# A change to a kernel

A Trainium2 kernel in raw Bass. Each change is traced through the code before it is run; then its result is given, and at the end why.

## The inputs

From the reference program:

~~~python
D_MODEL = 1024
BATCH = 1
SEQ = 512
DEPTH = 1
CHUNK = 64
CONV_W = D_MODEL
CONV_A_K = 3
LRU_W = D_MODEL
LRU_HEADS = 8
LRU_BW = LRU_W // LRU_HEADS
CONV_B_K = 4
LRU_C = 8.0
D_FF = 4 * D_MODEL
N_MOD = 6
N_IN = 3 * CONV_W + 2 * LRU_W + 2 * D_MODEL
EPS = 1e-6
SPLITS = (CONV_W, 2 * CONV_W, 3 * CONV_W, 3 * CONV_W + LRU_W,
          3 * CONV_W + 2 * LRU_W, 3 * CONV_W + 2 * LRU_W + D_MODEL)
kernel_name = "hybrid_shortconv_rglru_sandwich_adaln"
_drawn_inputs = setup_inputs
def setup_inputs(seed: int = 0) -> dict:
    key = jax.random.key(seed)
    ks = jax.random.split(key, 24)
    L, D = DEPTH, D_MODEL
    f32 = jnp.float32
    def nrm(k, shape, scale):
        return jax.random.normal(k, shape, f32) * scale
    u = jax.random.uniform(ks[15], (L, LRU_W), f32, 0.9, 0.999)
    return {
        "x": nrm(ks[0], (BATCH, SEQ, D), 1.0),
        "c": nrm(ks[1], (BATCH, D), 1.0),
        "w_mod": nrm(ks[2], (L, D, N_MOD * D), 0.5 * D ** -0.5),
        "b_mod": nrm(ks[3], (L, N_MOD * D), 0.02),
        "g_pre_mix": 1.0 + nrm(ks[4], (L, D), 0.02),
        "g_post_mix": 1.0 + nrm(ks[5], (L, D), 0.02),
        "w_in": nrm(ks[6], (L, D, N_IN), D ** -0.5),
        "conv_a_w": nrm(ks[7], (L, CONV_A_K, CONV_W), CONV_A_K ** -0.5),
        "conv_a_b": nrm(ks[8], (L, CONV_W), 0.02),
        "w_a_out": nrm(ks[9], (L, CONV_W, D), CONV_W ** -0.5),
        "conv_b_w": nrm(ks[10], (L, CONV_B_K, LRU_W), CONV_B_K ** -0.5),
        "conv_b_b": nrm(ks[11], (L, LRU_W), 0.02),
        "w_gate_r": nrm(ks[12], (L, LRU_HEADS, LRU_BW, LRU_BW), LRU_BW ** -0.5),
        "b_gate_r": nrm(ks[13], (L, LRU_W), 0.02),
        "w_gate_i": nrm(ks[14], (L, LRU_HEADS, LRU_BW, LRU_BW), LRU_BW ** -0.5),
        "b_gate_i": nrm(ks[16], (L, LRU_W), 0.02),
        "lru_lambda": jnp.log(u) - jnp.log1p(-u),
        "w_b_out": nrm(ks[17], (L, LRU_W, D), LRU_W ** -0.5),
        "w_o": nrm(ks[18], (L, D, D), D ** -0.5),
        "g_pre_mlp": 1.0 + nrm(ks[19], (L, D), 0.02),
        "g_post_mlp": 1.0 + nrm(ks[20], (L, D), 0.02),
        "w_mlp_up": nrm(ks[21], (L, D, D_FF), D ** -0.5),
        "w_mlp_down": nrm(ks[22], (L, D_FF, D), D_FF ** -0.5),
    }
def setup_inputs(seed=0):
    import zlib
    import numpy as np
    out = dict(_drawn_inputs(seed))
    spreads = {}
    factors = {'g_pre_mix': 5.911,
     'g_post_mix': 8.0,
     'conv_a_b': 64.0,
     'conv_b_b': 64.0,
     'b_gate_r': 200.0,
     'b_gate_i': 200.0,
     'g_pre_mlp': 28.139,
     'g_post_mlp': 104.964}
    for name, (base, spread) in spreads.items():
        noise = np.random.default_rng([zlib.crc32(name.encode()), seed]).standard_normal(out[name].shape)
        drawn = base * np.exp(spread * noise) if base else spread * noise
        out[name] = __import__('jax').numpy.asarray(drawn.astype(out[name].dtype))
    for name, factor in factors.items():
        out[name] = (out[name] * factor).astype(out[name].dtype)
    return out
~~~

## The kernel

This version passes the check below. Parts that the changes do not touch are left out, as marked.

~~~python
import concourse.bass as bass
from concourse import mybir
from contextlib import ExitStack
def hybrid_layer_kernel(nc, x, c, w_mod, b_mod, g_pre_mix, g_post_mix, w_in, conv_a_w, conv_a_b,
                        w_a_out, conv_b_w, conv_b_b, w_gate_r, b_gate_r, w_gate_i, b_gate_i,
                        lru_lambda, w_b_out, w_o, g_pre_mlp, g_post_mlp, w_mlp_up, w_mlp_down, out):
    f32 = mybir.dt.float32
    f32r = mybir.dt.float32r
    ALU = mybir.AluOpType
    ACT = mybir.ActivationFunctionType
    AX = mybir.AxisListType
    ds = bass.ds
    P = 128
    SEQ, D = x.shape[1], x.shape[2]
    NB = D // P
    TB = SEQ // P
    FB = w_mlp_up.shape[2] // P
    HALF = D // 2
# ... lines 19 to 21 left out
    RING = 4
# ... lines 23 to 35 left out
    w_in_v = w_in[0].rearrange("(k p) n -> p k n", p=P)
    w_a_v = w_a_out[0].rearrange("(k p) n -> p k n", p=P)
    w_b_v = w_b_out[0].rearrange("(k p) n -> p k n", p=P)
    w_o_v = w_o[0].rearrange("(k p) n -> p k n", p=P)
    w_up_v = w_mlp_up[0].rearrange("(k p) n -> p k n", p=P)
# ... lines 41 to 46 stand in the diff
    ctx = ExitStack()
    with ctx:
        def sem(name):
            return ctx.enter_context(nc.semaphore(name))
        def sb(name, shape, dt=f32):
            return ctx.enter_context(nc.sbuf_tensor(name, shape, dt))
        ident = sb("ident", [P, P])
        ones = sb("ones", [P, P])
# ... lines 55 to 57 left out
        mcol = sb("mcol", [P, 3 * NB])
# ... lines 59 to 67 left out
        ROW = SEQ * 4
# ... lines 69 to 73 left out
        O_XS, O_HT, O_YA, O_YB, O_RING, O_RAW, O_HM, O_MB, O_MR, O_GS = [
            base + KIB * k for k in (0, 16, 48, 80, 112, 144, 160, 176, 192, 200)]
        def at(name, shape, off, dt=f32):
            return nc.alloc_sbuf_tensor_at(name, shape, dt, offset=off)
        xs = at("xs", [P, TB, D], O_XS)
        sig_b = at("sig_b", [P, NB, SEQ], O_XS)
        ht_hi = at("ht_hi", [P, NB, SEQ], O_HT, f32r)
        ht_lo = at("ht_lo", [P, NB, SEQ], O_HT + 16 * KIB, f32r)
        wo2_hi = at("wo2_hi", [P, RING, D], O_HT, f32r)
        wo2_lo = at("wo2_lo", [P, RING, D], O_HT + 16 * KIB, f32r)
# ... lines 84 to 87 left out
        hid = at("hid", [P, FB, SEQ], O_HT)
        yb_hi = at("yb_hi", [P, NB, SEQ], O_YB, f32r)
        yb_lo = at("yb_lo", [P, NB, SEQ], O_YB + 16 * KIB, f32r)
        h2_hi = at("h2_hi", [P, 2, NB, TOK], O_YB, f32r)
        h2_lo = at("h2_lo", [P, 2, NB, TOK], O_YB + 16 * KIB, f32r)
        w_hi = at("w_hi", [P, RING, D], O_RING, f32r)
        w_lo = at("w_lo", [P, RING, D], O_RING + 16 * KIB, f32r)
        raw = at("raw", [P, RING, D], O_RAW)
# ... lines 96 to 104 stand in the diff
        sig_a = at("sig_a", [P, SEQ], O_GS + ROW)
        picked = at("picked", [P, HALF // P, P], O_GS)[:, :, :]
        M0_BUFS = 14
        mod0_raw = [at(f"mod0_raw{b}", [P, 2, 2 * P], off) for b, off in
                    enumerate([O_YB + 2 * KIB * b for b in range(12)] + [O_MR + 2 * KIB * b for b in range(2)])]
        mod0 = at("mod0", [P, 2, D], O_YB + 24 * KIB)
        vrows = at("vrows", [P, P], O_MB + 12 * KIB)
        erows = at("erows", [3 * NB, P], O_MB + 12 * KIB + 512)
        crows = at("crows", [NB, P], O_MB + 13 * KIB)
        raw0 = at("raw0", [P, NB, N_FIRST * P], O_YA)
        raw0b = at("raw0b", [P, NB, 2 * P], O_YA + 24 * KIB)
        w0_hi = at("w0_hi", [P, W0_RING, N_FIRST * P], O_XS, f32r)
        w0_lo = at("w0_lo", [P, W0_RING, N_FIRST * P], O_MB, f32r)
        xc, xc_hi, xc_lo, c_sb, ca, r_t, i_t, t_t, a_t, q_t = [
            at(nm, [P, SEQ], O_YB + ROW * k, f32r if nm in ("xc_hi", "xc_lo") else f32)
# ... lines 120 to 125 left out
        y1 = at("y1", [P, D], O_HM)
        xn2 = at("xn2", [P, D], O_HM + 4 * KIB)
        junk = at("junk", [P, D], O_HM + 12 * KIB)
        junk0 = at("junk0", [P, D], O_GS)
        relu_t = at("relu_t", [P, 2, SEQ], O_GS)
        h2f = [at("h2f0", [P, NB, TOK], O_MB + 4 * KIB), at("h2f1", [P, NB, TOK], O_MR)]
        tx = at("tx", [P, 4, NB // 2 * TOK], O_HT + 16 * KIB)
        tx_hi = [at(f"tx_hi{i}", [P, NB // 2, TOK], off, f32r)
                 for i, off in enumerate((O_HM, O_HM + 4 * KIB, O_MB, O_MB + 8 * KIB))]
        tx_lo = [at(f"tx_lo{i}", [P, NB // 2, TOK], off, f32r)
                 for i, off in enumerate((O_HM + 8 * KIB, O_HM + 12 * KIB, O_MB + 4 * KIB, O_MR))]
# ... lines 137 to 139 left out
        sums = at("sums", [P, 16, QUAD], O_YB + 8 * KIB)
# ... lines 141 to 160 left out
        ps = ctx.enter_context(nc.psum_tensor("ps", [P, 8, HALF], f32))
        B_R, B_I, B_T0, B_T1 = 4, 5, 6, 7
# ... lines 163 to 210 left out
        pool_in0 = sem("pool_in0")
# ... lines 212 to 245 left out
        xc_tap = sem("xc_tap")
# ... lines 247 to 262 left out
        c_copied = sem("c_copied")
        cv_ready = sem("cv_ready")
        ca_tap = sem("ca_tap")
        ca_conv = sem("ca_conv")
        ya_f32 = sem("ya_f32")
        ya_hi_ready = sem("ya_hi_ready")
        ya_lo_ready = sem("ya_lo_ready")
        gelu_ready = sem("gelu_ready")
        yb_f32 = sem("yb_f32")
        yb_hi_ready = sem("yb_hi_ready")
        yb_lo_ready = sem("yb_lo_ready")
        siga_ready = sem("siga_ready")
# ... lines 275 to 284 stand in the diff
        bout_scaled = sem("bout_scaled")
        m_f32 = sem("m_f32")
        m_hi_ready = sem("m_hi_ready")
        m_lo_ready = sem("m_lo_ready")
# ... lines 289 to 351 left out
        def done(n, j):
            return FIRST_DONE[n][j] if isinstance(n, int) else 4 * n + j + 1
        def gate_banks(n):
            return (1, 2) if isinstance(n, int) and n == 0 else (B_R, B_I)
# ... lines 356 to 359 left out
        def wait(eng, semaphore, count):
            if not isinstance(count, int) or count > 0:
                eng.wait_ge(semaphore, count)
        def mm3(dst, l_hi, l_lo, r_hi, r_lo, first, last, chained=False):
            nc.tensor.matmul(dst, l_hi, r_hi, start=first, stop=False, skip_group_check=chained)
# ... lines 365 to 387 left out
        def w_dn_part(upper, right, c):
            k = KHALF * upper + 2 * c
            return w_dn_v[:, k:k + 2, right * HALF:(right + 1) * HALF]
        DOWN_PART = {D_A11: (0, 0), D_A12: (1, 0), D_A22: (1, 1)}
# ... lines 392 to 397 stand in the diff
            first = {D_S1: (0, 1), D_S3: (0, 0)}
            added = {D_S1: (1, 1), D_S2: (0, 0), D_S4: (1, 0), D_S3: (0, 1)}
            before = {D_S2: D_S1, D_S4: D_S2}
            for p in SUMS:
                for c in range(CHUNKS):
                    start = w_dn_part(*first[p], c) if p in first else w_sums[SUMS.index(before[p]), c]
# ... lines 404 to 434 left out
        def _(sp_eng):
            def load_unit(u, slot, src):
                wait(sp_eng, w_lo_ready, split_count(u - RING))
# ... lines 438 to 442 left out
            def load_gates(n):
                wait(sp_eng, g_lo_ready, n)
                sp_eng.dma_start(graw[:, 0, :], w_gate_r[0, ds(n, 1)].rearrange("a p j -> p (a j)")).then_inc(graw_in, 16)
                sp_eng.dma_start(graw[:, 1, :], w_gate_i[0, ds(n, 1)].rearrange("a p j -> p (a j)")).then_inc(graw_in, 16)
# ... lines 447 to 492 left out
            def mod_and_next(n, nxt, nxt_cols):
                for j, (view, col) in enumerate(nxt_cols):
                    wait(sp_eng, mod_acc, 8 * n + 2 * j - 2)
                    sp_eng.sem_inc(loads_begun, 1)
                    sp_eng.dma_start(modraw[:, j % 2, :, :],
                                     w_mod_v[:, 2 * j:2 * j + 2, ds(2 * D + n * HALF, HALF)]).then_inc(modraw_in[j % 2], 16)
# ... lines 499 to 505 left out
            sp_eng.wait_ge(mod_acc, 8 * NB)
            sp_eng.dma_start(g_bc[:, 0, :], g_post_mix[0:1, :].to_broadcast([P, D])).then_inc(gbc_in, 16)
            sp_eng.dma_start(g_bc[:, 1, :], g_post_mlp[0:1, :].to_broadcast([P, D])).then_inc(gbc_in, 16)
# ... lines 509 to 517 left out
            def load_pair(n, b):
# ... lines 519 to 525 left out
                for i, (ks, col) in enumerate(((lower, f2), (upper, f2), (lower, f1), (upper, f1))):
                    sp_eng.dma_start(up_raw[:, b, i, :].rearrange("p (k n) -> p k n", k=NB // 2),
                                     w_up_v[:, ks, ds(col, P)]).then_inc(up_raw_in[b], 16)
# ... lines 529 to 553 left out
            for i, t in enumerate(Z_ORDER):
                for h in range(2):
                    sp_eng.wait_ge(z_out, 2 * i + h + 1)
                    sp_eng.dma_start(out_v[:, t, h * HALF:(h + 1) * HALF],
                                     xs[:, t, h * HALF:(h + 1) * HALF]).then_inc(out_done, 16)
            sp_eng.wait_ge(out_done, 16 * 2 * TB)
        @block.gpsimd
        def _(pool):
# ... lines 562 to 565 left out
            nc.gpsimd.memset(ones[:, :], 1.0).then_inc(const_ready, 1)
            nc.gpsimd.memset(eps_t[:, :], EPS).then_inc(const_ready, 1)
            def first_units_lo(k):
                pool.wait_ge(w0_hi_ready, k + 1)
                nc.gpsimd.tensor_tensor(w0_lo[:, k % W0_RING, :], raw0[:, k, :],
                                        w0_hi[:, k % W0_RING, :].bitcast(f32), ALU.subtract).then_inc(w0_lo_ready, 1)
            def input_lo(k):
                pool.wait_ge(h_hi, k + 1)
                nc.gpsimd.tensor_tensor(ht_lo[:, k, :], xnt[:, k, :], ht_hi[:, k, :].bitcast(f32), ALU.subtract).then_inc(h_lo, 1)
# ... lines 575 to 587 left out
            pieces = list(sum_pieces())
            def sum_piece(n):
                dst, start, more = pieces[n]
                wait(pool, sums_in, sums_count(n))
                pool.dma_start(dst, start).then_inc(sums_in, 16)
                pool.wait_ge(sums_in, sums_count(n) + 16)
                pool.dma_start(dst, more, accum_op=ALU.add).then_inc(sums_in, 16)
            for i in range(4):
                pool.wait_ge(unit_done, 4 * NB // 2 + 4 * i)
# ... lines 597 to 603 stand in the diff
            A = nc.scalar.activation
            def split_hi(u, slot, u_free=None):
                if u_free is None:
                    u_free = 0 if isinstance(u, int) and u < N_FIRST + RING else u - RING + 1
                wait(act, unit_done, u_free)
                act.wait_ge(raw_in[slot], raw_count(u))
                A(w_hi[:, slot, :], raw[:, slot, :], ACT.Copy).then_inc(w_hi_ready, 1)
# ... lines 611 to 615 left out
            A(c_act[:, :], ps[:, B_T0, 0:NB], ACT.Sigmoid).then_inc(sig_c, 1)
            A(ysum[:, 3 * TB - 2:3 * TB - 1], eps_t[:, 0:1], ACT.Sqrt)
            for t in range(TB):
                act.wait_ge(xr_in[t], 16)
                wait(act, x_sq, t)
                A(junk0[:, :], xs[:, t, :], ACT.Square, accum_out=stat[:, t:t + 1]).then_inc(x_sq, 1)
                act.wait_ge(x_sq, t + 1)
                A(stat[:, 4 + t:5 + t], stat[:, t:t + 1], ACT.Sqrt, scale=1.0 / D, bias=eps_t[:, 0:1]).then_inc(x_sqrt, 1)
            def first_units_hi(k):
# ... lines 625 to 627 left out
                A(w0_hi[:, k % W0_RING, :], raw0[:, k, :], ACT.Copy).then_inc(w0_hi_ready, 1)
            def modulate(k, g):
                act.wait_ge(col0_ready, col0_count(g))
                A(xnt[:, k, :], ps[:, k, :] if g == 0 else xnt[:, k, :], ACT.Identity, scale=s_mix[:, k:k + 1],
                  bias=mcol[:, k:k + 1]).then_inc(h_f32, 1)
                act.wait_ge(h_f32, k + 1)
                A(ht_hi[:, k, :], xnt[:, k, :], ACT.Copy).then_inc(h_hi, 1)
            act.wait_ge(x_tr, X_BANKS)
            for k in (4, 5, 2):
                A(xnt[:, k, :], ps[:, k, :], ACT.Copy).then_inc(xnt_ready, 1)
# ... lines 638 to 641 left out
            for k, late in X_LATE.items():
                A(xnt[:, k, :], ps[:, late, :], ACT.Copy).then_inc(xnt_ready, 1)
# ... lines 644 to 655 left out
            for i in range(2):
                A(w_hi[:, 2 + i, :].rearrange("p (k n) -> p k n", k=NB), raw0b[:, :, i * P:(i + 1) * P],
                  ACT.Copy).then_inc(w_hi_ready, 1)
            def split_gates(n):
                wait(act, gates_done, n)
                act.wait_ge(graw_in, 32 * (n + 1))
                A(g_hi[:, :, :], graw[:, :, :], ACT.Copy).then_inc(g_hi_ready, 1)
            def recurrence(n):
                act.wait_ge(gates_done, n + 1)
                bank_r, bank_i = gate_banks(n)
                A(r_t[:, :], ps[:, bank_r, :], ACT.Sigmoid, bias=cols[:, ds(C_BR + n, 1)]).then_inc(r_ready, 1)
                A(i_t[:, :], ps[:, bank_i, :], ACT.Sigmoid, bias=cols[:, ds(C_BI + n, 1)]).then_inc(i_ready, 1)
                act.wait_ge(r_ready, n + 1)
                A(t_t[:, :], r_t[:, :], ACT.Tanh, scale=k_pos[:, ds(n, 1)]).then_inc(t_ready, 1)
                A(a_t[:, :], r_t[:, :], ACT.Exp, scale=k_neg[:, ds(n, 1)]).then_inc(a_ready, 1)
# ... lines 671 to 675 left out
            def mix(n, after_xb, splits, ahead_of_ya=lambda: None):
                xb_bank = bank(n, 0)
                act.wait_ge(unit_done, done(n, 0))
                wait(act, xc_conv, 3 * n)
                A(xbp[:, KB - 1:], ps[:, xb_bank, :], ACT.Copy).then_inc(xb_copied, 1)
                wait(act, ix_ready, n)
                A(xc[:, :], ps[:, xb_bank, :], ACT.Identity, scale=cols[:, ds(C_BW + (KB - 1) * NB + n, 1)],
                  bias=cols[:, ds(C_BB + n, 1)]).then_inc(xc_tap, 1)
                first = isinstance(n, int)
                if first:
                    act.wait_ge(unit_done, done(n, 1))
                    wait(act, cv_ready, n)
                    A(c_sb[:, :], ps[:, bank(n, 1), :], ACT.Copy).then_inc(c_copied, 1)
# ... lines 689 to 691 left out
                wait(act, gates_done, n)
                act.wait_ge(xc_conv, 3 * (n + 1))
                A(xc_hi[:, :], xc[:, :], ACT.Copy).then_inc(xc_hi_ready, 1)
                split_gates(n)
                if not first:
                    act.wait_ge(unit_done, 4 * n + 2)
                    wait(act, cv_ready, n)
                    A(c_sb[:, :], ps[:, 1, :], ACT.Copy).then_inc(c_copied, 1)
                if splits[1] is not None:
                    split_hi(splits[1], splits[1] % RING if isinstance(n, int) else 1)
                act.wait_ge(cv_ready, n + 1)
                wait(act, ya_lo_ready, n)
                A(ca[:, :], cvp[:, KA - 1:], ACT.Identity, scale=cols[:, ds(C_AW + (KA - 1) * NB + n, 1)],
                  bias=cols[:, ds(C_AB + n, 1)]).then_inc(ca_tap, 1)
                if splits[2] is not None:
                    split_hi(splits[2], splits[2] % RING if isinstance(n, int) else 2)
                ahead_of_ya()
                act.wait_ge(ya_f32, n + 1)
                A(ya_hi[:, ds(n, 1), :], ca[:, None, :], ACT.Copy).then_inc(ya_hi_ready, 1)
                if splits[3] is not None:
                    split_hi(splits[3], splits[3] % RING if isinstance(n, int) else 3)
            act.wait_ge(const_ready, 6)
            act.wait_ge(sp_step, SP_STEPS + 1)
            mix(0, lambda: None, (8, None, 9, 10), lambda: recurrence(0))
            mix(1, lambda: recurrence_root(0), (None, 11, None, None))
            with act.Fori(2, NB) as n:
                split_hi(4 * n + RING, 0)
# ... lines 719 to 738 stand in the diff
                split_hi(U_GATE + 4 * n + 5, 1)
                act.wait_ge(yb_f32, n + 1)
                A(yb_hi[:, ds(n, 1), :], gel[:, None, :], ACT.Copy).then_inc(yb_hi_ready, 1)
# ... lines 742 to 761 stand in the diff
                    act.wait_ge(unit_done, U_BOUT + k + 1)
                act.wait_ge(raw_in[j], raw_count(U_WO + k))
                A((wo2_hi if k < RING else w_hi)[:, j, :], raw[:, j, :], ACT.Copy).then_inc(w_hi_ready, 1)
            for n in range(NB):
                if n in WO_FRONT:
                    w_o_hi(WO_FRONT[n])
                act.wait_ge(m_f32, n + 1)
                A(m_hi[:, n, :], hm[:, n, :], ACT.Copy).then_inc(m_hi_ready, 1)
# ... lines 770 to 774 left out
            def y_squares(t):
# ... lines 776 to 779 left out
                for h in range(2):
                    A(junk[:, h * HALF:(h + 1) * HALF], ps[:, 2 * (t % 2) + h, :], ACT.Square,
                      accum_out=ysum[:, 2 * t + h:2 * t + h + 1]).then_inc(y_sq, 1)
                    if h == 0:
                        act.wait_ge(y_sq, 3 * t + 1)
                        A(ysum[:, 2 * TB + t:2 * TB + t + 1], ysum[:, 2 * t:2 * t + 1], ACT.Identity, scale=1.0 / D,
                          bias=eps_t[:, 0:1]).then_inc(y_sq, 1)
                act.wait_ge(y_sq, 3 * t + 3)
                A(stat[:, 12:13], ysum[:, 2 * t + 1:2 * t + 2], ACT.Sqrt, scale=1.0 / D,
# ... lines 789 to 791 left out
            for t in range(TB):
# ... lines 793 to 800 left out
                A(stat[:, 13:14], stat[:, t:t + 1], ACT.Sqrt, scale=1.0 / D, bias=eps_t[:, 0:1]).then_inc(x1_sqrt, 1)
# ... lines 802 to 806 left out
                if t == 2:
                    act.wait_ge(gm_ready, 2)
                act.wait_ge(xn2_tr, t + 1)
                for k in range(NB // 2):
                    A(h2f[t // 2][:, k, t % 2 * P:(t % 2 + 1) * P], ps[:, B_R + 2 * (t % 2), k * P:(k + 1) * P], ACT.Identity,
                      scale=s_mlp[:, k:k + 1], bias=mcol[:, NB + k:NB + k + 1]).then_inc(h2_f32, 1)
                for part, semaphore in enumerate((h2_f32, h2_f32_dve)):
                    act.wait_ge(semaphore, NB // 2 * (t + 1))
                    ks = slice(part * NB // 2, (part + 1) * NB // 2)
                    cs = slice(t % 2 * P, (t % 2 + 1) * P)
                    A(h2_hi[:, t // 2, ks, cs], h2f[t // 2][:, ks, cs], ACT.Copy).then_inc(h2_hi_ready, 1)
            def conv_hidden(j):
                act.wait_ge(unit_done, U_UP + j + 1)
                wait(act, hid_ready, j - 1)
# ... lines 821 to 823 left out
            def tx_split_hi(i, count):
                act.wait_ge(tx_f32, count)
                A(tx_hi[i][:, :, :].rearrange("p k n -> p (k n)"), tx[:, i, :], ACT.Copy).then_inc(tx_hi_ready, 1)
            def op_hi_a1(n, b):
                act.wait_ge(up_raw_in[b], 64 * (n // 2 + 1) if isinstance(n, int) else 32 * (n - b + 2))
                A(wop_hi[:, OP_A11:OP_A12 + 1, :], up_raw[:, b, 2:4, :], ACT.Copy).then_inc(wop_hi_ready, 1)
            def op_hi_s21(n):
                act.wait_ge(sums_ready, 3 * n + 2)
                A(wop_hi[:, OP_S2:OP_S1 + 1, :], sums21(n), ACT.Copy).then_inc(wop_hi_ready, 1)
            def op_hi_s34(n):
                act.wait_ge(sums_ready, 3 * n + 3)
                A(wop_hi[:, OP_S3:OP_S4 + 1, :], sums34(n), ACT.Copy).then_inc(wop_hi_ready, 1)
            def op_hi_a22(n, b):
                A(wop_hi[:, OP_A22, :], up_raw[:, b, 1, :], ACT.Copy).then_inc(wop_hi_ready, 1)
            def hidden_f1(n):
# ... lines 839 to 841 left out
                A(hid[:, ds(NCONV + 2 * n, 1), :], cf[:, 0:1, :], ACT.Square).then_inc(hid_ready, 1)
            def hidden_hi(a):
# ... lines 844 to 855 left out
                A(hd_hi[:, a % 2, :, :], hid_part(upper, late, g), ACT.Copy).then_inc(hd_hi_ready, 1)
# ... lines 857 to 875 left out
            def pair(n, b, more):
                first = isinstance(n, int) and n == 0
# ... lines 878 to 974 left out
        def _(dve):
            V = nc.vector
            def f(t):
                return t.bitcast(f32)
# ... lines 979 to 1009 left out
            def accumulate(g, blocks):
                ks = GROUPS[g]
                cs = slice(ks[0] * P, (ks[-1] + 1) * P)
# ... lines 1013 to 1023 left out
            def modulation_columns(g):
# ... lines 1025 to 1027 left out
                for k in GROUPS[g]:
                    V.scalar_tensor_tensor(s_mix[:, k:k + 1], ps[:, B_T1, NB + k:NB + k + 1], cols[:, C_BC + k:C_BC + k + 1],
                                           cols[:, C_GX + k:C_GX + k + 1], ALU.add, ALU.mult).then_inc(col0_ready, 1)
            dve.wait_ge(cols_sum, 1)
            V.tensor_copy(cols[:, 0:NEARLY], ps[:, B_T0, P:P + NEARLY]).then_inc(cols_ready, 1)
            dve.wait_ge(cols_ready, 1)
            V.tensor_scalar(cols[:, C_BC:C_BC + NB], cols[:, C_BC:C_BC + NB], 1.0, None, ALU.add).then_inc(cols_ready, 1)
# ... lines 1035 to 1046 left out
            V.tensor_tensor(ht_lo[:, 0, :], xnt[:, 0, :], f(ht_hi[:, 0, :]), ALU.subtract).then_inc(h_lo, 1)
# ... lines 1048 to 1059 left out
            for i in range(2):
                dve.wait_ge(w_hi_ready, split_count(N_FIRST + i))
                V.tensor_tensor(w_lo[:, 2 + i, :].rearrange("p (k n) -> p k n", k=NB), raw0b[:, :, i * P:(i + 1) * P],
                                f(w_hi[:, 2 + i, :]).rearrange("p (k n) -> p k n", k=NB), ALU.subtract).then_inc(w_lo_ready, 1)
            def diagonal_product(src, count):
                wait(dve, diag_step, 2 * count)
                V.tensor_tensor(picked, src.rearrange("p (b j) -> p b j", j=P),
                                ident[:, None, :].to_broadcast([P, HALF // P, P]), ALU.mult).then_inc(diag_step, 1)
            def diagonal_sum(dst, count):
                dve.wait_ge(diag_step, 2 * count + 1)
                V.tensor_reduce(dst, picked, AX.X, ALU.add).then_inc(diag_step, 1)
            def recurrence_gates(n):
# ... lines 1072 to 1074 left out
                V.scalar_tensor_tensor(q_t[:, :], q_t[:, :], 1.0, t_t[:, :], ALU.add, ALU.mult).then_inc(q2_ready, 1)
            def recurrence_scan(n):
# ... lines 1077 to 1080 left out
                V.tensor_tensor_scan(hm[:, ds(n, 1), :].rearrange("p a n -> p (a n)"), a_t[:, :], i_t[:, :], 0.0, ALU.mult, ALU.add).then_inc(scan_ready, 1)
            def mix(n, after_conv, splits, ahead_of_ya=lambda: None):
                first = isinstance(n, int)
                if first:
                    dve.wait_ge(unit_done, done(n, 2))
                    dve.wait_ge(c_copied, n + 1)
                    wait(dve, ca_conv, 2 * n)
                    V.tensor_tensor(cvp[:, KA - 1:], c_sb[:, :], ps[:, bank(n, 2), :], ALU.mult).then_inc(cv_ready, 1)
                dve.wait_ge(xc_tap, n + 1)
                for k in range(KB - 1):
                    wait(dve, xc_conv, 3 * n + k)
                    V.scalar_tensor_tensor(xc[:, :], xbp[:, k:k + SEQ], cols[:, ds(C_BW + k * NB + n, 1)], xc[:, :],
                                           ALU.mult, ALU.add).then_inc(xc_conv, 1)
                after_conv()
                dve.wait_ge(xc_hi_ready, n + 1)
                wait(dve, gates_done, n)
                V.tensor_tensor(xc_lo[:, :], xc[:, :], f(xc_hi[:, :]), ALU.subtract).then_inc(xc_lo_ready, 1)
                dve.wait_ge(g_hi_ready, n + 1)
                V.tensor_tensor(g_lo[:, :, :], graw[:, :, :], f(g_hi[:, :, :]), ALU.subtract).then_inc(g_lo_ready, 1)
                if not first:
                    dve.wait_ge(unit_done, 4 * n + 3)
                    dve.wait_ge(c_copied, n + 1)
                    wait(dve, ca_tap, n)
                    V.tensor_tensor(cvp[:, KA - 1:], c_sb[:, :], ps[:, 2, :], ALU.mult).then_inc(cv_ready, 1)
                if splits[0] is not None:
                    split_lo(splits[0], splits[0] % RING)
                if splits[1] is not None:
                    split_lo(splits[1], splits[1] % RING if isinstance(n, int) else 1)
                dve.wait_ge(ca_tap, n + 1)
                for k in range(KA - 1):
                    wait(dve, ca_conv, 2 * n + k)
                    V.scalar_tensor_tensor(ca[:, :], cvp[:, k:k + SEQ], cols[:, ds(C_AW + k * NB + n, 1)], ca[:, :],
                                           ALU.mult, ALU.add).then_inc(ca_conv, 1)
                if splits[2] is not None:
                    split_lo(splits[2], splits[2] % RING if isinstance(n, int) else 2)
                dve.wait_ge(unit_done, done(n, 3))
                dve.wait_ge(ca_conv, 2 * (n + 1))
                V.tensor_tensor(ca[:, :], ca[:, :], ps[:, bank(n, 3), :], ALU.mult).then_inc(ya_f32, 1)
                ahead_of_ya()
                dve.wait_ge(ya_hi_ready, n + 1)
                V.tensor_tensor(ya_lo[:, ds(n, 1), :], ca[:, None, :], f(ya_hi[:, ds(n, 1), :]), ALU.subtract).then_inc(ya_lo_ready, 1)
                if splits[3] is not None:
                    split_lo(splits[3], splits[3] % RING if isinstance(n, int) else 3)
            mix(0, lambda: None, (8, None, 9, 10), lambda: recurrence_gates(0))
            mix(1, lambda: recurrence_scan(0), (None, 11, None, None))
            with dve.Fori(2, NB) as n:
                split_lo(4 * n + RING, 0)
                recurrence_gates(n - 1)
                mix(n, lambda: recurrence_scan(n - 1), (None,) + tuple(4 * n + RING + j for j in range(1, RING)))
# ... lines 1130 to 1140 stand in the diff
                        wait(dve, mod_acc, 8 * n + 2 * j + a)
                        V.scalar_tensor_tensor(modb[:, ds(n * HALF, HALF)], modraw[:, j % 2, a, :],
                                               c_act[:, 2 * j + a:2 * j + a + 1], modb[:, ds(n * HALF, HALF)],
                                               ALU.mult, ALU.add).then_inc(mod_acc, 1)
                mod_chunk(0)
                dve.wait_ge(gelu_ready, n + 1)
# ... lines 1147 to 1153 stand in the diff
                V.tensor_tensor(yb_lo[:, ds(n, 1), :], gel[:, None, :], f(yb_hi[:, ds(n, 1), :]), ALU.subtract).then_inc(yb_lo_ready, 1)
                mod_chunk(2)
                dve.wait_ge(unit_done, U_GATE + 4 * n + 3)
                dve.wait_ge(siga_ready, n + 1)
                V.tensor_tensor(hm[:, ds(n, 1), :], sig_a[:, None, :], ps[:, 2:3, :], ALU.mult).then_inc(m_part, 1)
# ... lines 1159 to 1189 stand in the diff
                                           ALU.add, ALU.mult).then_inc(colf_ready, 1)
                dve.wait_ge(m_hi_ready, n + 1)
                V.tensor_tensor(m_lo[:, n, :], hm[:, n, :], f(m_hi[:, n, :]), ALU.subtract).then_inc(m_lo_ready, 1)
                if n < RING:
                    split_lo(U_BOUT + n + RING, n)
                if n in WO_BACK:
                    w_o_lo(WO_BACK[n])
            def sum_13(n, b):
                dve.wait_ge(up_raw_in[b], 64 * (n // 2 + 1) if isinstance(n, int) else 32 * (n - b + 2))
                V.tensor_tensor(sums13(n), up_raw[:, b, 1:3, :],
                                up_raw[:, b, 0:1, :].to_broadcast([P, 2, QUAD]), ALU.add).then_inc(sums_ready, 1)
            def sum_2(n, b):
                dve.wait_ge(sums_ready, 3 * n + 1)
                V.tensor_tensor(sums21(n)[:, 0, :], sums21(n)[:, 1, :], up_raw[:, b, 2, :], ALU.add).then_inc(sums_ready, 1)
            def sum_4(n, b):
                dve.wait_ge(sums_ready, 3 * n + 2)
# ... lines 1206 to 1214 stand in the diff
                                    modb[:, h * HALF:(h + 1) * HALF], ALU.mult).then_inc(y_gained, 1)
                dve.wait_ge(y_sqrt, t + 1)
                V.reciprocal(stat[:, 14:15], stat[:, 12:13]).then_inc(y_rstd, 1)
                dve.wait_ge(y_rstd, t + 1)
                dve.wait_ge(y_gained, 2 * t + 2)
                dve.wait_ge(xr_in[t], 32)
                V.scalar_tensor_tensor(xs[:, t, :], y1[:, :], stat[:, 14:15], xs[:, t, :], ALU.mult, ALU.add).then_inc(x1_ready, 1)
# ... lines 1222 to 1228 left out
                wait(dve, xn2_tr, t)
# ... lines 1230 to 1237 left out
                cs = slice(t % 2 * P, (t % 2 + 1) * P)
                for k in range(NB // 2, NB):
                    V.tensor_scalar(h2f[t // 2][:, k, cs], ps[:, B_I + 2 * (t % 2), (k - NB // 2) * P:(k - NB // 2 + 1) * P],
                                    s_mlp[:, k:k + 1], mcol[:, NB + k:NB + k + 1], ALU.mult, ALU.add).then_inc(h2_f32_dve, 1)
                if t == TB - 1:
                    sum_4(0, 0)
                for part in range(2):
                    dve.wait_ge(h2_hi_ready, 2 * t + part + 1)
                    ks = slice(part * NB // 2, (part + 1) * NB // 2)
                    V.tensor_tensor(h2_lo[:, t // 2, ks, cs], h2f[t // 2][:, ks, cs], f(h2_hi[:, t // 2, ks, cs]),
                                    ALU.subtract).then_inc(h2_lo_ready, 1)
            b11, b21, b12, b22 = [h2f[half][:, part * NB // 2:(part + 1) * NB // 2, :].rearrange("p k n -> p (k n)")
                                  for half in range(2) for part in range(2)]
            def tx_split_lo(i, count):
                dve.wait_ge(tx_hi_ready, count)
                V.tensor_tensor(tx_lo[i][:, :, :].rearrange("p k n -> p (k n)"), tx[:, i, :],
                                f(tx_hi[i][:, :, :]).rearrange("p k n -> p (k n)"), ALU.subtract).then_inc(tx_lo_ready, 1)
            def op_lo_a1(n, b):
                dve.wait_ge(wop_hi_ready, SPLITS * n + 1)
                V.tensor_tensor(wop_lo[:, OP_A11:OP_A12 + 1, :], up_raw[:, b, 2:4, :], f(wop_hi[:, OP_A11:OP_A12 + 1, :]),
                                ALU.subtract).then_inc(wop_lo_ready, 1)
            def op_lo_s21(n):
                dve.wait_ge(wop_hi_ready, SPLITS * n + 2)
                V.tensor_tensor(wop_lo[:, OP_S2:OP_S1 + 1, :], sums21(n), f(wop_hi[:, OP_S2:OP_S1 + 1, :]),
                                ALU.subtract).then_inc(wop_lo_ready, 1)
            def op_lo_s34(n):
                dve.wait_ge(wop_hi_ready, SPLITS * n + 3)
                V.tensor_tensor(wop_lo[:, OP_S3:OP_S4 + 1, :], sums34(n), f(wop_hi[:, OP_S3:OP_S4 + 1, :]),
                                ALU.subtract).then_inc(wop_lo_ready, 1)
            def op_lo_a22(n, b):
                dve.wait_ge(wop_hi_ready, SPLITS * n + 4)
                V.tensor_tensor(wop_lo[:, OP_A22, :], up_raw[:, b, 1, :], f(wop_hi[:, OP_A22, :]),
                                ALU.subtract).then_inc(wop_lo_ready, 1)
            def pair(n, b, more):
# ... lines 1272 to 1281 left out
                wait(dve, cf1_relu, n)
                wait(dve, hid_ready, NCONV + 2 * n - 1)
                V.tensor_tensor(cf[:, 0, 0:TOK], p1_sb[:, :], ps[:, R3[b], 0:TOK], ALU.add).then_inc(c11_ready, 1)
# ... lines 1285 to 1289 left out
                wait(dve, cf2_relu, 2 * n)
                V.tensor_tensor(c22_sb[:, :], p5_sb[:, :], ps[:, R1[b], 0:TOK], ALU.add).then_inc(c22_ready, 1)
# ... lines 1292 to 1298 left out
                V.tensor_tensor(cf[:, 0, TOK:SEQ], u2_sb[:, :], ps[:, R2[b], 0:TOK], ALU.add).then_inc(c12_ready, 1)
            def split_lo_down(i):
                dve.wait_ge(w_hi_ready, split_count(U_DOWN + i))
                V.tensor_tensor(w_lo[:, i % RING, :], down_raw[i % RAW_SLOTS], f(w_hi[:, i % RING, :]), ALU.subtract).then_inc(w_lo_ready, 1)
            def hidden_lo(a):
                p, g = divmod(a, DGROUPS)
                dve.wait_ge(hd_hi_ready, a + 1)
                V.tensor_tensor(hd_lo[:, a % 2, :, :], hid_part(*HD_PART[p], g), f(hd_hi[:, a % 2, :, :]),
                                ALU.subtract).then_inc(hd_lo_ready, 1)
# ... lines 1308 to 1344 left out
            def z_gain(t, h, src):
                cs = slice(h * HALF, (h + 1) * HALF)
                V.tensor_tensor(y2[:, t % 2, cs], src, modb[:, 3 * D + h * HALF:3 * D + (h + 1) * HALF],
                                ALU.mult).then_inc(y_gained, 1)
            def z_rows(t, gained):
# ... lines 1350 to 1353 left out
                for h in range(2):
                    cs = slice(h * HALF, (h + 1) * HALF)
# ... lines 1356 to 1389 left out
        def _(pe):
# ... lines 1391 to 1426 left out
            nc.tensor.transpose(ps[:, B_T0, P:P + NEARLY], erows[:, :], ident[0:NEARLY, 0:NEARLY]).then_inc(cols_sum, 1)
# ... lines 1428 to 1450 left out
            for k in range(NB):
                pe.wait_ge(w0_lo_ready, k + 1)
                pe.wait_ge(h_lo, k + 1)
                for i, (j, col, n) in enumerate(FIRST_UNITS):
# ... lines 1455 to 1462 left out
                    cs = slice(col * P, (col + 1) * P)
# ... lines 1464 to 1471 left out
            def gates(n):
                pe.wait_ge(xc_lo_ready, n + 1)
                pe.wait_ge(g_lo_ready, n + 1)
                bank_r, bank_i = gate_banks(n)
                if isinstance(n, int) and n < 2:
                    pe.wait_ge(c_copied, n + 1)
                    pe.wait_ge(cv_ready, n + 1)
                else:
                    pe.wait_ge(r_ready, n)
                mm3(ps[:, bank_r, :], g_hi[:, 0, :], g_lo[:, 0, :], xc_hi[:, :], xc_lo[:, :], True, True)
                if not isinstance(n, int) or n >= 2:
                    pe.wait_ge(i_ready, n)
                mm3(ps[:, bank_i, :], g_hi[:, 1, :], g_lo[:, 1, :], xc_hi[:, :], xc_lo[:, :], True, True).then_inc(gates_done, 1)
            def mix(n):
                pe.wait_ge(xc_tap, n)
                column_unit(4 * n, 0, ht_hi, ht_lo, 0)
                gates(n - 1)
                pe.wait_ge(c_copied, n)
                column_unit(4 * n + 1, 1, ht_hi, ht_lo, 1)
                pe.wait_ge(cv_ready, n)
                column_unit(4 * n + 2, 2, ht_hi, ht_lo, 2)
                pe.wait_ge(ya_f32, n)
                column_unit(4 * n + 3, 3, ht_hi, ht_lo, 3)
            gates(0)
            column_unit(N_FIRST + 1, 3, ht_hi, ht_lo, bank(1, 3))
            pe.wait_ge(xc_tap, 1)
# ... lines 1498 to 1500 left out
            gates(1)
            pe.wait_ge(i_ready, 1)
            column_unit(10, 2, ht_hi, ht_lo, 2)
            pe.wait_ge(xc_tap, 2)
# ... lines 1505 to 1511 stand in the diff
                after_g()
                pe.wait_ge(bank_sems[1], n + before)
                column_unit(u + 1, 1, ht_hi, ht_lo, 1)
# ... lines 1515 to 1537 stand in the diff
                    column_unit(U_BOUT + RING * q + j, j, yb_hi, yb_lo, j)
            TR_AFTER = 5
            def transposes(t):
                pe.wait_ge(xn2_ready, t + 1)
                if t >= 2:
# ... lines 1543 to 1548 left out
            for t in range(TB):
# ... lines 1550 to 1554 left out
                for k in order:
# ... lines 1556 to 1559 left out
                    for h in range(2):
                        cs = slice(h * HALF, (h + 1) * HALF)
                        last = mm3(ps[:, 2 * (t % 2) + h, :], m_hi[:, k, t * P:(t + 1) * P], m_lo[:, k, t * P:(t + 1) * P],
                                   wh[:, k % RING, cs], wl[:, k % RING, cs], k == order[0], k == order[-1])
# ... lines 1564 to 1569 left out
            def up_first(j, half, halfway=lambda: None):
                pe.wait_ge(w_lo_ready, split_count(U_UP + j))
                for k in range(NB):
                    if k % (NB // 2) == 0:
                        pe.wait_ge(h2_lo_ready, 4 * half + 3 + k // (NB // 2))
# ... lines 1575 to 1590 left out
            def product(op, x_hi, x_lo, bank, opens, closes):
                for k in range(NB // 2):
                    cs = slice(k * P, (k + 1) * P)
# ... lines 1594 to 1599 left out
            def pair(n, b, more):
                first = isinstance(n, int) and n == 0
                pe.wait_ge(wop_lo_ready, SPLITS * n + 1)
                wait(pe, cf2_relu, 2 * n - 3)
# ... lines 1604 to 1606 left out
                wait(pe, c11_ready, n - 1)
# ... lines 1608 to 1613 left out
                wait(pe, c12_ready, n - 1)
# ... lines 1615 to 1628 left out
            def down(a, tb, ks):
                p, g = divmod(a, DGROUPS)
                for k in ks:
# ... lines 1632 to 1634 left out
                    cs = slice(k % 2 * HALF, (k % 2 + 1) * HALF)
# ... lines 1636 to 1683 left out
~~~

## The check

Each version is built for the chip and then run in the instruction-level simulator with its race detector on. The run must end, and the outputs must be finite and agree with the reference within bounds. A version can fail by a data race, a semaphore race, a deadlock, NaN or inf, wrong values, a read of memory that it has not written, or a refusal by the build. The simulator fills memory that was never written with NaN and refuses most reads of bytes that still belong to an earlier tile.

## Change 1, to the kernel above

~~~diff
--- before.py
+++ after.py
@@ -41,6 +41,7 @@
     w_dn_v = w_mlp_down[0].rearrange("(k p) n -> p k n", p=P)
     w_mod_v = w_mod[0].rearrange("(k p) n -> p k n", p=P)
     w_sums = nc.dram_tensor("w_dn_sums", (4, CHUNKS, P, 2, HALF), f32, kind="Internal").ap()
+    mod_row = nc.dram_tensor("mod_row", (1, 4 * D), f32, kind="Internal").ap()
     x_v = x[0].rearrange("(t p) d -> p t d", p=P)
     out_v = out[0].rearrange("(t p) d -> p t d", p=P)
     COL_B, COL_C, COL_V, COL_XB, COL_G, COL_UA, COL_UB = [j * D for j in range(7)]
@@ -96,9 +97,6 @@
         xnt = at("xnt", [P, NB, SEQ], O_HM)
         hm = at("hm", [P, NB, SEQ], O_HM)
         modb = at("modb", [P, 4 * D], O_MB)
-        modb_lo = at("modb_lo", [P, 4 * D], O_MB, f32r)
-        modb_hi = at("modb_hi", [P, HALF], O_XS + (NB - 1) * ROW, f32r)
-        modb_hi_last = at("modb_hi_last", [P, HALF], O_HT, f32r)
         modraw = at("modraw", [P, 2, 2, HALF], O_MR)
         g_bc = at("g_bc", [P, 2, D], O_MR)
         gel = at("gel", [P, SEQ], O_GS)
@@ -275,10 +273,6 @@
         m_part = sem("m_part")
         sigb_ready = sem("sigb_ready")
         mod_acc = sem("mod_acc")
-        mod_hi_ready = sem("mod_hi_ready")
-        mod_lo_ready = sem("mod_lo_ready")
-        mod_sum = sem("mod_sum")
-        mod_copied = sem("mod_copied")
         diag_step = sem("diag_step")
         colf_ready = sem("colf_ready")
         gm_ready = sem("gm_ready")
@@ -392,6 +386,10 @@
         def chunk_rows(i):
             p, c = divmod(i, CHUNKS)
             return w_sums[SUMS.index(p), c] if p in SUMS else w_dn_part(*DOWN_PART[p], c)
+        TREE = (P // 2, P // 4, P // 8, P // 16, P // 32, P // 64, P // 128)
+        MOD_PARTS = ((0, 3 * D, 6), (3 * D, 4 * D, NB))
+        def mod_count(i):
+            return 16 * (1 + (i + 1) * (len(TREE) + 2))
         def sums_count(n):
             return 32 * n
         def sum_pieces():
@@ -597,7 +595,23 @@
                 nc.gpsimd.memset(modb[:, i * D:(i + 1) * D], 0.0).then_inc(zeromb_ready, 1)
             pool.wait_ge(zeromb_ready, 4)
             pool.dma_start(modb[0:1, :], b_mod[0:1, 2 * D:6 * D]).then_inc(pool_in0, 16)
-            for n in range(len(pieces)):
+            def mod_rows(i):
+                first, end, blocks = MOD_PARTS[i]
+                cs = slice(first, end)
+                pool.wait_ge(mod_acc, 8 * blocks)
+                done = 16 * (1 + i * (len(TREE) + 2))
+                for half in TREE:
+                    pool.dma_start(modb[0:half, cs], modb[half:2 * half, cs], accum_op=ALU.add).then_inc(pool_in0, 16)
+                    done += 16
+                    pool.wait_ge(pool_in0, done)
+                pool.dma_start(mod_row[0:1, cs], modb[0:1, cs]).then_inc(pool_in0, 16)
+                pool.wait_ge(pool_in0, done + 16)
+                pool.dma_start(modb[:, cs], mod_row[0:1, cs].to_broadcast([P, end - first])).then_inc(pool_in0, 16)
+            MOD_AT = 11
+            for n in range(0, len(pieces)):
+                if n == MOD_AT:
+                    mod_rows(0)
+                    mod_rows(1)
                 sum_piece(n)
         @block.scalar
         def _(act):
@@ -719,20 +733,11 @@
                 recurrence(n - 1)
                 mix(n, lambda: recurrence_root(n - 1), (None,) + tuple(4 * n + RING + j for j in range(1, RING)))
             recurrence(NB - 1)
-            def mod_hi(n, hi):
-                A(hi[:, :], modb[:, ds(n * HALF, HALF)], ACT.Copy).then_inc(mod_hi_ready, 1)
-            def mod_columns(n):
-                A(modb[:, ds(n * HALF, HALF)], ps[:, B_T0, :], ACT.Copy).then_inc(mod_copied, 1)
             def gate(n):
-                later = not isinstance(n, int)
                 act.wait_ge(unit_done, U_GATE + 4 * n + 1)
                 wait(act, yb_lo_ready, n)
                 A(gel[:, :], ps[:, 0, :], ACT.Gelu_apprx_tanh).then_inc(gelu_ready, 1)
-                if later:
-                    act.wait_ge(mod_acc, 8 * n)
                 split_hi(U_GATE + 4 * n + 4, 0)
-                if later:
-                    mod_hi(n - 1, modb_hi)
                 act.wait_ge(unit_done, U_GATE + 4 * n + 2)
                 wait(act, m_part, n)
                 A(sig_a[:, :], ps[:, 1, :], ACT.Sigmoid).then_inc(siga_ready, 1)
@@ -742,20 +747,12 @@
                 split_hi(U_GATE + 4 * n + 6, 2)
                 act.wait_ge(unit_done, U_GATE + 4 * n + 4)
                 A(sig_b[:, ds(n, 1), :], ps[:, 3:4, :], ACT.Sigmoid).then_inc(sigb_ready, 1)
-                if later:
-                    act.wait_ge(mod_sum, n)
                 split_hi(U_GATE + 4 * n + 7, 3)
-                if later:
-                    mod_columns(n - 1)
             recurrence_root(NB - 1)
             act.wait_ge(scan_ready, NB)
             gate(0)
             with act.Fori(1, NB) as n:
                 gate(n)
-            act.wait_ge(mod_acc, 8 * NB)
-            mod_hi(NB - 1, modb_hi_last)
-            act.wait_ge(mod_sum, NB)
-            mod_columns(NB - 1)
             def w_o_hi(k):
                 j = k % RING
                 if k >= RING:
@@ -1130,11 +1127,7 @@
             recurrence_gates(NB - 1)
             recurrence_scan(NB - 1)
             dve.wait_ge(pool_in0, 16)
-            def mod_lo(n, hi):
-                dve.wait_ge(mod_hi_ready, n + 1)
-                V.tensor_tensor(modb_lo[:, ds(n * HALF, HALF)], modb[:, ds(n * HALF, HALF)], f(hi[:, :]),
-                                ALU.subtract).then_inc(mod_lo_ready, 1)
-            def gate(n, after_g):
+            def gate(n):
                 def mod_chunk(j):
                     dve.wait_ge(modraw_in[j % 2], 16 * (2 * n + j // 2 + 1))
                     for a in range(2):
@@ -1147,7 +1140,6 @@
                 dve.wait_ge(scan_ready, n + 1)
                 V.tensor_tensor(gel[:, None, :], gel[:, None, :], hm[:, ds(n, 1), :], ALU.mult).then_inc(yb_f32, 1)
                 split_lo(U_GATE + 4 * n + 4, 0)
-                after_g()
                 mod_chunk(1)
                 split_lo(U_GATE + 4 * n + 5, 1)
                 dve.wait_ge(yb_hi_ready, n + 1)
@@ -1159,31 +1151,31 @@
                 split_lo(U_GATE + 4 * n + 6, 2)
                 mod_chunk(3)
                 split_lo(U_GATE + 4 * n + 7, 3)
-            gate(0, lambda: None)
+            gate(0)
             with dve.Fori(1, NB) as n:
-                gate(n, lambda: mod_lo(n - 1, modb_hi))
-            mod_lo(NB - 1, modb_hi_last)
+                gate(n)
             def w_o_lo(k):
                 j = k % RING
                 dve.wait_ge(w_hi_ready, wo_count(k))
                 hi, lo = (wo2_hi, wo2_lo) if k < RING else (w_hi, w_lo)
                 V.tensor_tensor(lo[:, j, :], raw[:, j, :], f(hi[:, j, :]), ALU.subtract).then_inc(w_lo_ready, 1)
+            DIAGONALS = range(2, 2 + RING)
             for n in range(NB):
                 dve.wait_ge(unit_done, U_BOUT + n + 1)
                 dve.wait_ge(sigb_ready, n + 1)
                 V.tensor_tensor(sig_b[:, n, :], sig_b[:, n, :], ps[:, n % RING, :], ALU.mult).then_inc(bout_scaled, 1)
-                if n < RING:
-                    dve.wait_ge(mod_copied, 6)
-                    diagonal_product(modb[:, D + n * HALF:D + (n + 1) * HALF], n)
-                else:
+                if n >= RING:
                     w_o_lo(WO_FRONT[n])
+                if n in DIAGONALS:
+                    i = n - DIAGONALS[0]
+                    dve.wait_ge(pool_in0, mod_count(0))
+                    diagonal_product(modb[:, D + i * HALF:D + (i + 1) * HALF], i)
                 dve.wait_ge(bout_scaled, n + 1)
                 V.tensor_tensor(hm[:, n, :], hm[:, n, :], sig_b[:, n, :], ALU.add).then_inc(m_f32, 1)
-                if n < RING:
-                    diagonal_sum(mcol[:, NB + 4 * n:NB + 4 * n + 4], n)
-                elif n == RING:
+                if n in DIAGONALS:
+                    diagonal_sum(mcol[:, NB + 4 * i:NB + 4 * i + 4], i)
+                elif n == DIAGONALS[-1] + 1:
                     dve.wait_ge(gbc_in, 32)
-                    dve.wait_ge(mod_copied, 8)
                     V.tensor_tensor(modb[:, 0:D], modb[:, 0:D], g_bc[:, 0, :], ALU.mult).then_inc(gm_ready, 1)
                     dve.wait_ge(diag_step, 2 * RING)
                     V.scalar_tensor_tensor(s_mlp[:, :], mcol[:, 2 * NB:3 * NB], 1.0, cols[:, C_GM:C_GM + NB],
@@ -1206,9 +1198,11 @@
                 V.tensor_tensor(sums34(n)[:, 1, :], sums21(n)[:, 0, :], up_raw[:, b, 3, :], ALU.add).then_inc(sums_ready, 1)
             w_o_lo(NB - 1)
             dve.wait_ge(gm_ready, 1)
-            V.tensor_tensor(modb[:, 3 * D:4 * D], modb[:, 3 * D:4 * D], g_bc[:, 1, :], ALU.mult).then_inc(gm_ready, 1)
             dve.wait_ge(m_lo_ready, NB)
             for t in range(TB):
+                if t == 1:
+                    dve.wait_ge(pool_in0, mod_count(1))
+                    V.tensor_tensor(modb[:, 3 * D:4 * D], modb[:, 3 * D:4 * D], g_bc[:, 1, :], ALU.mult).then_inc(gm_ready, 1)
                 for h in range(2):
                     dve.wait_ge(y_sq, 3 * t + 2 * h + 1)
                     V.tensor_tensor(y1[:, h * HALF:(h + 1) * HALF], ps[:, 2 * (t % 2) + h, :],
@@ -1505,7 +1499,7 @@
             column_unit(11, 3, ht_hi, ht_lo, 3)
             with pe.Fori(3, NB) as n:
                 mix(n)
-            def gate(n, bank_sems, before, after_g, after_a):
+            def gate(n, bank_sems, before, after_g):
                 u = U_GATE + 4 * n
                 pe.wait_ge(bank_sems[0], n + before)
                 column_unit(u, 0, ht_hi, ht_lo, 0)
@@ -1515,23 +1509,15 @@
                 pe.wait_ge(bank_sems[2], n + before)
                 pe.wait_ge(ya_lo_ready, NB)
                 column_unit(u + 2, 2, ya_hi, ya_lo, 2)
-                after_a()
                 pe.wait_ge(bank_sems[3], n + before)
                 column_unit(u + 3, 3, ht_hi, ht_lo, 3)
-            def mod_columns(n, hi):
-                pe.wait_ge(mod_lo_ready, n + 1)
-                wait(pe, mod_copied, n)
-                nc.tensor.matmul(ps[:, B_T0, :], ones[:, :].bitcast(f32r), hi[:, :], start=True, stop=False)
-                nc.tensor.matmul(ps[:, B_T0, :], ones[:, :].bitcast(f32r), modb_lo[:, ds(n * HALF, HALF)], start=False, stop=True).then_inc(mod_sum, 1)
-            gate(0, (xc_tap, c_copied, cv_ready, ya_f32), NB, lambda: gates(NB - 1), lambda: None)
+            gate(0, (xc_tap, c_copied, cv_ready, ya_f32), NB, lambda: gates(NB - 1))
             with pe.Fori(1, NB) as n:
-                gate(n, (gelu_ready, siga_ready, m_part, sigb_ready), 0, lambda: None, lambda: mod_columns(n - 1, modb_hi))
+                gate(n, (gelu_ready, siga_ready, m_part, sigb_ready), 0, lambda: None)
             pe.wait_ge(yb_lo_ready, NB)
             for j, bank_sem in enumerate((gelu_ready, siga_ready, m_part, sigb_ready)):
                 pe.wait_ge(bank_sem, NB)
                 column_unit(U_BOUT + j, j, yb_hi, yb_lo, j)
-                if j == 0:
-                    mod_columns(NB - 1, modb_hi_last)
             with pe.Fori(1, NB // RING) as q:
                 for j in range(RING):
                     pe.wait_ge(bout_scaled, RING * (q - 1) + j + 1)
~~~

### Trace

1. Hunks in order.
 - New DRAM `mod_row` (1, 4*D).
 - `modb_lo`, `modb_hi`, `modb_hi_last` are removed.
 - Semaphores `mod_hi_ready`, `mod_lo_ready`, `mod_sum`, `mod_copied` are removed.
 - `TREE` (64 … 1), `MOD_PARTS` and `mod_count` are added.
 - Pool: `mod_rows(0)` and `mod_rows(1)` run before piece 11, on `modb`, `mod_row`, `pool_in0`.
 - ACT: `mod_hi` and `mod_columns` are gone, with waits on `mod_acc` and `mod_sum`.
 - DVE: `mod_lo` is gone; the diagonals move to n = 2..5 behind `pool_in0`; the second gain on `modb` moves to t == 1.
 - PE: the ones matmuls into bank `B_T0` are gone.

2. Names. Do removed semaphores survive in printed lines? `mod_copied`, `mod_sum`, `mod_hi_ready` and `mod_lo_ready` have no printed user left. The `gate` calls on PE pass four arguments to a four-parameter function, and on DVE one. `pieces`, `pool_in0` and `mod_acc` exist before use.

3. Counts. `mod_count(0)` = 16 * (1 + 9) = 160 and `mod_count(1)` = 16 * 19 = 304. For i = 0, `done` starts at 16 (the `b_mod` load) and seven tree steps take it to 128. The store to `mod_row` makes 144, which is awaited, and the broadcast makes 160. For i = 1, `done` starts at 160, the tree ends at 272, the store at 288 and the broadcast at 304. The totals agree.

4. Tree data. half = 64: partitions 0..63 += 64..127; half = 32: 0..31 += 32..63; the last adds partition 1 to 0. Each step is followed by `pool.wait_ge(pool_in0, done)`, so successive accumulates are ordered by completion, as the Trainium skill's page "DMA: Bandwidth & Descriptors" demands for accumulating DMAs. Row 0 holds `b_mod` from the start, other rows start at zero, so row 0 ends as the full sum. Accumulation is issued from GpSimd, which that page allows. No PSUM is touched. The 3072-element rows exceed the CCE element count of 2048 mentioned there; whether one descriptor is cut is not shown, so nothing is concluded.

5. DVE accumulation against the tree. Does part 0 start only after its columns are final? Blocks n = 0..5 cover columns 0 to 3*D, with eight `mod_acc` increments each, and `pool.wait_ge(mod_acc, 48)` covers them. While part 0 runs, DVE writes columns 3*D and up only. Part 1 waits 64. These writers are disjoint or ordered.

6. The join between the two parts. At the end of `mod_rows(0)`:
 `pool.dma_start(modb[:, cs], mod_row[0:1, cs].to_broadcast(...)).then_inc(pool_in0, 16)`
 No wait follows it. `mod_rows(1)` begins with `pool.wait_ge(mod_acc, 64)`, which is a DVE accumulation count and says nothing about the broadcast. Next it issues
 `pool.dma_start(modb[0:64, cs], modb[64:128, cs], accum_op=ALU.add).then_inc(pool_in0, 16)`.
 At that point `pool_in0` is 144, and two DMAs may be in flight, each adding 16.

7. Who waits between? The pool's own wait is for 176 = 144 + 32, which only both completions meet, so it is sound. DVE, at n = 2, executes `dve.wait_ge(pool_in0, mod_count(0))`, that is 160. Either completion takes 144 to 160. If the part-1 tree step finishes first, or the two sets of sixteen engine increments mix, DVE proceeds with the broadcast still writing.

8. Can another edge close this? Before n = 2 DVE has passed `unit_done`, `sigb_ready` and its own accumulations, none of which follows from the broadcast. DVE has issued all 64 `mod_acc` increments before its DIAGONALS wait, so nothing keeps the part-1 step back until DVE has passed 160. Does the shared Pool queue order the completions? The same skill page states that completion is not FIFO per issuing engine, that two DMAs in flight on one semaphore can satisfy a wait early, and that the same queue is no substitute for a wait. The broadcast moves 128 rows of 12 KiB and the tree step 64 rows of 4 KiB, so the later one is the smaller. The suspicion stands: a wait for 160 that different increments can meet.

9. Consequence in data. `diagonal_product(modb[:, D:D+HALF], 0)` would read columns the broadcast is writing, and at n = 6 `modb[:, 0:D]` is multiplied in place. The values would be partial sums on most partitions. The root is the semaphore.

10. `mod_count(1)` = 304 at t == 1: the last `pool_in0` increment is the broadcast of part 1, and `done + 16` was awaited before it, so only that DMA meets it. This one is exact.

11. Diagonals. For n = 2..5, i = 0..3 covers columns D to 3*D and `mcol` NB to 3*NB. `picked` lies over `gel`; the last `gel` reads are ACT's `yb_hi` copy and DVE's own `yb_lo`, and PE waits `yb_lo_ready` NB before the `U_BOUT` units that DVE awaits. At n = 6 `diag_step` >= 8 matches four products and four sums.

12. Removed ACT waits. `w_o_hi` for k < 4 writes `wo2_hi` over `ht_hi`. `gate(NB-1)` on ACT waits `unit_done` for `U_GATE + 4n + 4`, the last printed unit that reads `ht_hi`. With `modb_hi_last` gone, no later reader of `ht_hi` is printed. That reuse is safe.

13. `h2f1` over `g_bc` at `O_MR`: ACT waits `gm_ready` 2 at t == 2, which DVE raises at t == 1. `h2f0` over `modb` columns D to 3*D follows the diagonal sums through `s_mlp`. With `mod_columns` gone, bank `B_T0` loses a user only.

14. Deadlock. Pool pieces 0..10 wait only on `sums_in`. `mod_acc` 64 comes from DVE gates, which wait for nothing from the tree. DVE's later waits on `pool_in0` are served by a pool that does not need DVE then. No cycle is visible.

15. Weighing. The arithmetic, placement and removed hazards hold. The fault is DVE's wait for 160 while two unordered DMAs raise `pool_in0`. It exists by structure whatever the timing, and the race detector should meet it first as a semaphore race, with a data race on `modb` as its shadow. The remaining doubt is whether the detector treats Pool DMAs as finishing in order, which no printed line shows. The forecast is a semaphore race.

Verdict before the run: it fails with a semaphore race (chance of passing: 17 in 100).

### Result

The version was refused by the build.

~~~text
AssertionError: dma_start(accum_op=add): each DMA descriptor would accumulate 3072 source elements, over the DGE compute engine's limit of 2048 (NEURON_ISA_TPB_DMA_MAX_CCE_ELEMENT); on TRN2 such a descriptor aborts, hangs or returns wrong sums. Pass max_dma_last_dim=8192 (bytes) or smaller to split the rows.
  line 1667, in kernel: hybrid_layer_kernel(nc, *args)
  line 558, in hybrid_layer_kernel: @block.gpsimd
  line 613, in _: mod_rows(0)
  line 604, in mod_rows: pool.dma_start(modb[0:half, cs], modb[half:2 * half, cs], accum_op=ALU.add).then_inc(pool_in0, 16)
~~~

## Trying a fix

The build refuses the tree's accumulating copy in `mod_rows(0)`. `MOD_PARTS[0]` is (0, 3 * D, 6) and D is 1024, so `cs` gives each partition one contiguous row of 3072 elements, or 12288 bytes, and one descriptor would accumulate all of it. The limit is 2048. Part 1 has rows of 1024 and fits; the plain store and broadcast of part 0 do not accumulate. The change's tree line set this off. A repair must cut rows of the accumulating copy while keeping one completion of 16 per step, so that `mod_count` holds; a limit of 4 * D bytes gives three equal pieces. The refusal came before any race could show, and the fault of steps 6 to 8 stands beside it: the broadcast needs its own wait at 160 before part 1 raises `pool_in0`.

~~~diff
--- before.py
+++ after.py
@@ -602,5 +602,6 @@
                 done = 16 * (1 + i * (len(TREE) + 2))
                 for half in TREE:
-                    pool.dma_start(modb[0:half, cs], modb[half:2 * half, cs], accum_op=ALU.add).then_inc(pool_in0, 16)
+                    pool.dma_start(modb[0:half, cs], modb[half:2 * half, cs], accum_op=ALU.add,
+                                   max_dma_last_dim=4 * D).then_inc(pool_in0, 16)
                     done += 16
                     pool.wait_ge(pool_in0, done)
@@ -608,4 +609,5 @@
                 pool.wait_ge(pool_in0, done + 16)
                 pool.dma_start(modb[:, cs], mod_row[0:1, cs].to_broadcast([P, end - first])).then_inc(pool_in0, 16)
+                pool.wait_ge(pool_in0, done + 32)
             MOD_AT = 11
             for n in range(0, len(pieces)):
~~~

Every accumulating descriptor of the tree now covers at most 1024 elements, below 2048, and each tree step still adds 16. The new wait counts 160 for part 0 and 304 for part 1, so every increment above 160 comes after those that DVE's wait counts. In `mod_rows` Pool needs nothing from DVE beyond `mod_acc`, so no cycle is seen. The remaining risks are how the option splits an SBUF row and a left-out line that relies on the old order of `gm_ready` or of the pieces. Chance of passing: 80 in 100.

The patched version passed the check.

The run confirms that the patched version builds and passes the check; it was not run on a chip. The patch cures the refusal. No run tested the added wait alone, so the semaphore race is not shown. That wait gives up the overlap of part 0's broadcast with part 1's first tree step. After part 1 it only holds back piece 11, which is more order than the fault needs; a separate semaphore for part 1 would keep both overlaps.

## Why change 1 failed

The deciding rule is the limit on the elements that one descriptor of an accumulating DMA may cover. The message states it, and the Trainium skill's page "DMA: Bandwidth & Descriptors" gives the same CCE maximum for trn2. Before the change nothing accumulated into `modb` by DMA: ones matmuls into bank `B_T0` summed the partitions, and each took HALF = 512 columns.

On a chip. The build refuses this version, so no program exists and nothing reaches a chip.

The trace in hindsight. Step 4 went wrong. It saw the row exceed the element count and closed with "whether one descriptor is cut is not shown, so nothing is concluded". The page it used also says that one descriptor moves one contiguous run of the last dim. The row is 12 KiB, and the call asks for no split, so the figures pointed to one descriptor over the limit. Step 15 then weighed the version without it, although a build refusal is met before any race.

The second fault, in steps 6 to 8, is sound as reasoning: DVE's wait for 160 could be met by part 1's first tree step while the broadcast was in flight. In the patched version the added wait orders the two. Whether the race detector would have reported it was not run. The counts 160, 176 and 304 are right.

To carry over. When a change adds a DMA with `accum_op`, multiply out the contiguous run of each row in elements and compare it with the 2048-element limit; where the call splits the rows, compare the pieces. A limit that a row is seen to exceed must be followed to a conclusion before later races are ranked.
